# A change to a kernel

A Trainium2 kernel in Tile. Each change is traced through the code before it is run; then its result is given, and at the end why.

## The inputs

From the reference program:

~~~python
D_MODEL = 1024
BATCH = 1
SEQ = 1024
DEPTH = 1
CHUNK = 64
RET_HEADS = 4
RET_DK = 128
RET_DV = 256
RET_QK_WIDTH = RET_HEADS * RET_DK
RET_V_WIDTH = RET_HEADS * RET_DV
LRU_WIDTH = 1024
LRU_BLOCKS = 4
LRU_BLOCK = LRU_WIDTH // LRU_BLOCKS
LRU_CONV = 4
LRU_C = 8.0
LRU_MIN_RAD = 0.9
LRU_MAX_RAD = 0.999
D_FF = 3 * D_MODEL
FFN_CONV = 3
ROPE_BASE = 10000.0
RMS_EPS = 1e-6
GN_EPS = 1e-6
IN_SIZES = (RET_QK_WIDTH, RET_QK_WIDTH, RET_V_WIDTH, RET_V_WIDTH,
            LRU_WIDTH, LRU_WIDTH, D_MODEL, D_MODEL)
D_IN = sum(IN_SIZES)
SPLIT_POINTS = tuple(sum(IN_SIZES[:i + 1]) for i in range(len(IN_SIZES) - 1))
kernel_name = "chunk_causal_retention_rglru_gated_hybrid"
_drawn_inputs = setup_inputs
def setup_inputs(seed: int = 0) -> dict:
    key = jax.random.key(seed)
    ks = jax.random.split(key, 24)
    def nrm(k, shape, scale):
        return jax.random.normal(k, shape, jnp.float32) * scale
    def gain(k, shape):
        return 1.0 + 0.02 * jax.random.normal(k, shape, jnp.float32)
    x = jax.random.normal(ks[0], (BATCH, SEQ, D_MODEL), jnp.float32)
    start = jax.random.randint(ks[1], (BATCH, 1), 0, 64) * CHUNK
    positions = (start + jnp.arange(SEQ)[None, :]).astype(jnp.int32)
    u = jax.random.uniform(ks[12], (DEPTH, LRU_WIDTH), jnp.float32,
                           LRU_MIN_RAD ** 2, LRU_MAX_RAD ** 2)
    a0 = jnp.sqrt(u)
    lru_lambda = jnp.log(a0) - jnp.log1p(-a0)
    return {
        "x": x,
        "positions": positions,
        "norm1_w": gain(ks[2], (DEPTH, D_MODEL)),
        "w_in": nrm(ks[3], (DEPTH, D_MODEL, D_IN), D_MODEL ** -0.5),
        "merge_gate_b": nrm(ks[4], (DEPTH, 2, D_MODEL), 0.02),
        "ret_gn_w": gain(ks[5], (DEPTH, RET_V_WIDTH)),
        "w_ret_o": nrm(ks[6], (DEPTH, RET_V_WIDTH, D_MODEL), RET_V_WIDTH ** -0.5),
        "lru_conv_w": nrm(ks[7], (DEPTH, LRU_CONV, LRU_WIDTH), LRU_CONV ** -0.5),
        "lru_conv_b": nrm(ks[8], (DEPTH, LRU_WIDTH), 0.02),
        "lru_w_r": nrm(ks[9], (DEPTH, LRU_BLOCKS, LRU_BLOCK, LRU_BLOCK), LRU_BLOCK ** -0.5),
        "lru_b_r": nrm(ks[10], (DEPTH, LRU_BLOCKS, LRU_BLOCK), 0.02),
        "lru_w_i": nrm(ks[11], (DEPTH, LRU_BLOCKS, LRU_BLOCK, LRU_BLOCK), LRU_BLOCK ** -0.5),
        "lru_b_i": nrm(ks[13], (DEPTH, LRU_BLOCKS, LRU_BLOCK), 0.02),
        "lru_lambda": lru_lambda,
        "w_lru_o": nrm(ks[14], (DEPTH, LRU_WIDTH, D_MODEL), LRU_WIDTH ** -0.5),
        "w_out": nrm(ks[15], (DEPTH, D_MODEL, D_MODEL), D_MODEL ** -0.5),
        "norm2_w": gain(ks[16], (DEPTH, D_MODEL)),
        "ffn_w_up": nrm(ks[17], (DEPTH, D_MODEL, 2 * D_FF), D_MODEL ** -0.5),
        "ffn_conv_w": nrm(ks[18], (DEPTH, FFN_CONV, D_FF), FFN_CONV ** -0.5),
        "ffn_conv_b": nrm(ks[19], (DEPTH, D_FF), 0.02),
        "ffn_w_down": nrm(ks[20], (DEPTH, D_FF, D_MODEL), D_FF ** -0.5),
        "norm_f_w": gain(ks[21], (D_MODEL,)),
    }
def setup_inputs(seed=0):
    import zlib
    import numpy as np
    out = dict(_drawn_inputs(seed))
    spreads = {}
    factors = {'norm1_w': 3.523,
     'merge_gate_b': 8.0,
     'ret_gn_w': 7.903,
     'lru_conv_b': 9.326,
     'lru_b_r': 52.314,
     'lru_b_i': 39.811,
     'norm2_w': 12.268,
     'ffn_conv_b': 17.492,
     'norm_f_w': 7.543}
    for name, (base, spread) in spreads.items():
        noise = np.random.default_rng([zlib.crc32(name.encode()), seed]).standard_normal(out[name].shape)
        drawn = base * np.exp(spread * noise) if base else spread * noise
        out[name] = __import__('jax').numpy.asarray(drawn.astype(out[name].dtype))
    for name, factor in factors.items():
        out[name] = (out[name] * factor).astype(out[name].dtype)
    return out
~~~

## The kernel

This version passes the check below. Parts that the changes do not touch are left out, as marked.

~~~python
import heapq
import math
import sys
from collections import deque
from contextlib import contextmanager
import numpy as np
import concourse.bass as bass
import concourse.tile as tile
from concourse import mybir
from concourse._compat import with_exitstack
F32 = mybir.dt.float32
F32R = mybir.dt.float32r
# ... lines 13 to 15 left out
P = 128
D = 1024
T = 1024
KT = 8
TH = 512
# ... lines 21 to 23 left out
_PARAMS = [
    ("norm1_w", 8), ("norm2_w", 8), ("merge_gate_b", 16), ("ret_gn_w", 8),
# ... lines 26 to 36 left out
def _consts():
    c = np.zeros((P, NCONST), np.float64)
    c[:, C_INVF] = np.tile((10000.0 ** (-(np.arange(64) / 64.0))).astype(np.float32), 2)
    i = np.arange(P)
# ... lines 41 to 51 left out
    c[:, C_ID:C_ID + P] = np.eye(P)
# ... lines 53 to 60 left out
def _turn_pieces(scale):
    from fractions import Fraction
    pi = Fraction(314159265358979323846264338327950288419716939937510, 10 ** 50)
    t = Fraction(scale) / (2 * pi)
# ... lines 65 to 67 left out
    for b in (12, 24, 36):
        v = Fraction(math.floor(lo * 2 ** b), 2 ** b)
        out.append(float(v))
        lo -= v
    return out
class VT:
    __slots__ = ("kind", "shape", "dt", "acc", "real", "slot", "left", "plan", "end", "name", "whole", "tracked", "w",
                 "alt")
    def __init__(self, kind, shape, dt, name):
        self.kind, self.shape, self.dt, self.name = kind, shape, dt, name
        self.acc = []
# ... lines 79 to 82 left out
        self.w = math.prod(shape[1:]) // TH if kind == "u" else 1
# ... lines 84 to 116 left out
class Fixed:
    __slots__ = ("real", "shape", "acc", "tracked", "whole", "kind", "dt")
    def __init__(self, real, shape, tracked=True):
        self.real, self.shape, self.tracked = real, tuple(shape), tracked
        self.acc = []
        self.whole = False
        self.kind = self.dt = None
class Ref:
    __slots__ = ("base", "ops", "shape", "box", "dims")
    def __init__(self, base, ops=(), shape=None, box=None, dims=()):
        self.base, self.ops = base, ops
        self.shape = tuple(base.shape) if shape is None else shape
        self.box, self.dims = box, dims
    def __getitem__(self, idx):
# ... lines 131 to 134 left out
        if box is None:
            box, dims = tuple((0, n) for n in self.shape), tuple(range(len(self.shape)))
        box, keep = list(box), []
        for d, (n, i) in enumerate(zip(self.shape, t)):
            a, b = (i, i + 1) if not isinstance(i, slice) else i.indices(n)[:2]
            if isinstance(i, slice):
                shape.append(b - a)
            if box:
                o = box[dims[d]][0]
                box[dims[d]] = (o + a, o + b)
                if isinstance(i, slice):
                    keep.append(dims[d])
# ... lines 147 to 155 left out
    def rearrange(self, pat, **kw):
        return Ref(self.base, self.ops + (("rearrange", pat, kw),), self.shape, self.box or ())
    def view(self, f, n=None):
        return Ref(self.base, self.ops + (("view", f),), self.shape if n is None else (self.shape[0], n), self.box or ())
# ... lines 160 to 203 left out
class Prog:
# ... lines 205 to 210 left out
        self.after = []
        self.floor = -1e9
        self.hold = 0.0
    def add(self, eng, how, args, kw, line):
# ... lines 215 to 220 left out
        for k, v in kw.items():
            if isinstance(v, Ref):
                (outs if k == "accum_out" else ins).append(v)
# ... lines 224 to 227 left out
        for b, box, w in both:
            if isinstance(b, VT) and b not in uses:
                uses.append(b)
            for q, qw, qbox in b.acc:
                if (w or qw) and _hit(b.whole, box, qbox):
                    if q.eng == "PE" and o.eng == "PE":
# ... lines 234 to 238 left out
        for b, box, w in both:
            if w:
                if b.whole and o.eng == "PE":
                    b.acc = [x for x in b.acc if x[0].eng != "PE"]
                else:
                    b.acc = [x for x in b.acc if x[0] is o or not _covers(b.whole, box, x[2])]
            b.acc.append((o, w, box))
        for q in self.after:
            pred[q.i] = max(pred.get(q.i, 0), q.lat)
        self.after = []
        o.pred, o.uses, o.succ = [(self.ops[i], l) for i, l in pred.items()], uses, []
        for q, l in o.pred:
            q.succ.append((o, l))
        if how == "matmul" and self.side is None:
# ... lines 253 to 255 left out
        if o.eng == "PE":
            self.t += o.occ
        self.ops.append(o)
        return o
    def cost(self, o, how, n, outs, ins, args, kw):
        ps = any(r.psum for r in ins)
# ... lines 262 to 267 left out
        elif o.eng == "PE":
            if how == "transpose":
                o.occ, o.lat = 108, 330
            elif args[1].dt is F32R:
# ... lines 272 to 274 left out
        elif o.eng == "DVE":
            if how in ("tensor_scalar", "tensor_copy", "memset") and not ps and not any(r.psum for r in outs):
# ... lines 277 to 288 left out
        elif o.eng == "ACT":
# ... lines 290 to 292 left out
            extra = (60 if scal else 0) + (20 if func is not None else 0)
            o.occ, o.lat = c + (52 if ps else 95) + extra, c + (195 if ps else 230) + extra
# ... lines 295 to 303 left out
    def prune(self):
        live = set()
        for o in reversed(self.ops):
            outs = [o.args[0]] + [v for k, v in o.kw.items() if k == "accum_out"]
            if o.eng == "PE" or any(isinstance(r.base, Fixed) for r in outs) or any(q.i in live for q, _ in o.succ):
# ... lines 309 to 316 left out
    def plan(self):
        ops = self.ops
        asap = [0.0] * len(ops)
        for o in ops:
            t = o.pos if o.eng == "PE" and not o.side else 0.0
# ... lines 322 to 328 left out
        def push(o):
            latest = le[o.i]
            if o.eng == "PE" and not o.side:
                latest = o.pos
            else:
# ... lines 334 to 337 left out
                elif o.slack is not None:
# ... lines 339 to 355 left out
    def run(self, caps):
# ... lines 357 to 359 left out
        for o in self.ops:
            if o.eng != "PE" and all(v.kind == "u" for v in o.uses):
                o.bias = self.JITTER * rng.random()
        for _ in range(self.ROUNDS):
# ... lines 364 to 368 left out
            if best is None or self.span < best[0]:
# ... lines 370 to 378 left out
    def blame(self):
        seen, end = set(), 0.0
        for o in self.order:
            if o.eng != "PE":
# ... lines 383 to 387 left out
            for _ in range(12):
                if o.eng != "PE" and o.i not in seen and o.start - o.ready > self.STALL:
                    seen.add(o.i)
                    o.bias += min(o.start - o.ready, self.URGE)
                q, l = max(o.pred, key=lambda x: x[0].start + x[1], default=(None, 0))
                if q is None or q.eng == "PE" and not q.side:
                    break
                o = q
    def forward(self, caps):
# ... lines 397 to 424 left out
        ready = {"DVE": [], "ACT": [], "SP": [], "POOL": [], "PE": []}
        main = deque(o for o in ops if o.eng == "PE" and not o.side)
        soon = {e: [] for e in ready}
        events = []
        for o in ops:
            o.ready = o.hold
            if nleft[o.i] == 0 and not (o.eng == "PE" and not o.side):
# ... lines 432 to 445 left out
        def can(o, t):
            if o.dma and self.AHEAD <= len(lands) < self.FIRST and lands[-self.AHEAD] > t:
                return False
            need = [v for v in o.uses if v.slot is None]
# ... lines 450 to 465 left out
        def start(o, t):
# ... lines 467 to 473 left out
            if o.dma:
                dma_free = max(t + 700, dma_free) + o.dma / 262144 * self.TILE
                lat = max(dma_free + self.LAND - t, 2300.0)
                if o.eng == "SP" and len(lands) < self.FIRST:
                    lands.append(t + lat)
# ... lines 479 to 481 left out
            order.append(o)
            n += 1
            o.allocs = [v for v in o.uses if v.slot is None]
# ... lines 485 to 504 left out
            for q, l in o.succ:
                q.ready = max(q.ready, t + l + lat - o.lat + (self.MARGIN if q.eng == "PE" and q.side else 0.0))
                nleft[q.i] -= 1
                if nleft[q.i] == 0:
                    if not (q.eng == "PE" and not q.side):
# ... lines 510 to 512 left out
            if o.eng == "PE" and not o.side:
# ... lines 514 to 517 left out
        while n < total:
# ... lines 519 to 521 left out
            if not events:
                left = [o for o in ops if o.start is None]
# ... lines 524 to 529 left out
            for e in ("PE", "ACT", "DVE", "SP", "POOL"):
# ... lines 531 to 535 left out
                pick, key, seen, held = None, 1e18, 0, []
                while ready[e] and seen < self.LOOK:
                    k, i = heapq.heappop(ready[e])
                    held.append((k, i))
# ... lines 540 to 544 left out
                    seen += 1
# ... lines 546 to 549 left out
                mine = main[0] if e == "PE" and main else None
                if mine is not None and nleft[mine.i] == 0 and mine.ready <= t and can(mine, t):
                    if pick is None or key > mine.pos + self.EAGER:
                        pick = mine
                        main.popleft()
                for k, i in held:
                    if pick is None or i != pick.i:
                        heapq.heappush(ready[e], (k, i))
                if pick is not None:
# ... lines 559 to 577 left out
    def emit(self, engines, make, behind):
        at, sent = {}, []
        for o in self.order:
# ... lines 581 to 584 left out
            for r in (*o.args, *o.kw.values()):
                if isinstance(r, Ref) and any(k[0] == "alias" for k in r.ops) and r.base.alt is None:
# ... lines 587 to 591 left out
            if o.dma and o.eng == "SP" and len(sent) < self.FIRST:
                if len(sent) >= self.AHEAD:
                    behind(inst, sent[-self.AHEAD])
                sent.append(inst)
SMALL = (("par", (P, NPAR)), ("cst", (P, NCONST)), ("st", (P, 16)), ("nst", (P, 7, 8)), ("lt", (P, 2, 8)),
         ("state0", (P, 256)), ("state1", (P, 256)), ("bst", (P, 4, 6)),
         ("mv", (P, 4, 2)), ("rs", (P, 3, 4)), ("rowt", (P, T)),
         ("ones", (P, 1)), ("rcol", (P, 2, 32)), ("rrow", (P, 2, 32)))
PRE = (0, 0, 4, 2)
HALVED = ("w2", "w3", "u0", "u1")
SPILL = (("row", (2, 1, T)), ("og", (KT, P, T)), ("u", (KT, P, T)), ("y", (KT, P, T)), ("sg", (2, KT, P, T)), ("t1", (KT, P, T)),
         ("x1", (T, D)), ("xb", (KT, P, T)), ("td", (3, 4, 2, P, 2, TH)), ("to", (2, 4, 2, P, 2, TH)), ("ff", (3, 8, P, 2, 4, P)), ("rot", (4, P, T)),
         ("ss", (sum(PRE), 2, 2, P, T)), ("v", (2, KT, P, TH)),
         ("kt", (HEADS, 2, 4, P, P)), ("ot", (HEADS, 2, 4, P, 2, P)))
# ... lines 606 to 625 left out
TEARLY = 6000.0
# ... lines 627 to 633 left out
FLAT, PAIR, QUAD = (P, 2 * TH), (P, 2, TH), (P, 2, 2, TH)
class Job:
    def __init__(self, src, op, emit, done=None, post=None, fast=True, pre=None, js=(0, 1, 2, 3), shape=FLAT,
# ... lines 637 to 640 left out
def record(prog, fx):
    V, S, G, PE, SY = (Engine(prog, n) for n in ("DVE", "ACT", "POOL", "PE", "SP"))
    par, cst, st, nst, lt = (fx[n] for n in ("par", "cst", "st", "nst", "lt"))
    rst, bst, mv, rs = fx["rst"], fx["bst"], fx["mv"], fx["rs"]
    row_d, og_d, u_d, y_d, sg_d, t1_d, x1_d, xb_d, td_d, to_d, ff_d, rot_d, ss_d, v_d, kt_d, ot_d = (
        fx[n + "_d"] for n in ("row", "og", "u", "y", "sg", "t1", "x1", "xb", "td", "to", "ff", "rot", "ss", "v", "kt", "ot"))
    x, positions, normf, w_in, w_v, w_ro, w_lo, w_out, w_up, w_dn, w_gate, out, xt = (
        fx[n] for n in ("x", "positions", "normf", "w_in", "w_v", "w_ro", "w_lo", "w_out", "w_up", "w_dn", "w_gate", "out", "xt"))
    ident = cst[:, C_ID:C_ID + P]
    def get(name, shape=(P, TH), dt=F32):
        return Ref(VT("u", shape, dt, name))
    def sm():
        return Ref(VT("sm", (P, P), F32, "sc"))
    def bank(kind="g"):
        return Ref(VT(kind, (P, TH), F32, kind))
    def pc(name, i):
        return par[:, PCOL[name] + i:PCOL[name] + i + 1]
    def cut(t, h):
        if h is None:
            return t
        return t[:, h] if len(t.shape) == 3 else t[:, TH * h:TH * h + TH]
# ... lines 662 to 664 left out
    def within(slack, side=False):
        was = prog.slack, prog.side
        prog.slack, prog.side = slack, side
        yield
        prog.slack, prog.side = was
# ... lines 670 to 675 left out
    def blocks(jb):
        raw, blk, sums = {}, {}, []
        def load(m):
            if m not in raw:
# ... lines 680 to 683 left out
                else:
                    raw[m] = get("wr", FLAT)
                    SY.dma_start(raw[m], jb.src(m))
            return raw[m]
        def both(a, b, t, here=False):
            hi, lo = split(t, "w", here)
            blk[a], blk[b] = (hi, lo, 0), (hi, lo, TH)
        def block(nm):
            if nm in blk:
                return blk[nm]
            if nm in ("A11", "A12") or not jb.fast:
# ... lines 695 to 698 left out
                else:
                    both(f"A{m + 1}1", f"A{m + 1}2", load(m), not jb.fast or jb.pres is not None)
            elif jb.pres is not None:
# ... lines 702 to 705 left out
                else:
                    i = int(nm[1])
                    p, done = jb.pres
                    if done:
                        v, t = get("wh", FLAT, F32R), get("wr", FLAT, F32R)
                        SY.dma_start(v.bitcast(F32), p[i // 2, 0])
                        SY.dma_start(t.bitcast(F32), p[i // 2, 1])
                        for c, n in ((0, nm), (TH, f"S{i + 1}")):
                            blk[n] = v, t, c
                    else:
                        t = get("wr", FLAT)
                        SY.dma_start(t, p[i // 2, 0])
                        both(nm, f"S{i + 1}", t, True)
            elif nm == "S1":
                r1, r2 = load(0), load(1)
                s = get("ws", FLAT)
                V.tensor_add(cut(s, 0), cut(r2, 0), cut(r2, 1))
                V.tensor_add(cut(s, 1), cut(s, 0), cut(r1, 0))
                sums.append(s)
# ... lines 725 to 736 left out
    def advance(budget):
        budget *= max(1, len(back))
        while back and budget > 0:
            prog.floor = 60000.0
            with within(SLACK, True):
                c = next(back[0], None)
            prog.floor = -1e9
            if c is None:
# ... lines 745 to 750 left out
    def after(jb):
        g = jb.post() if jb.post is not None else None
        if g is not None:
            back.append(g)
        count[0] += 1
        if todo and count[0] >= PRE_AT and (count[0] - PRE_AT) % PRE_STEP == 0:
            back.append(presum(*todo.pop(0)))
    def mm_std(group):
        made = [(blocks(jb), [get("ua", jb.shape), get("ub", jb.shape)]) for jb in group]
        for h in range(2):
            for jb, (block, d) in zip(group, made):
                ps = [bank(), bank()]
                for k in range(KT):
                    o = jb.op[f"B{k // 4 + 1}{h + 1}", k % 4]
                    for m in range(2):
                        hi, lo, c0 = block(f"A{m + 1}{k // 4 + 1}")
                        c = slice(c0 + 128 * (k % 4), c0 + 128 * (k % 4) + 128)
                        for i, (a, b) in enumerate(PASSES):
                            PE.matmul(ps[m], (hi, lo)[a][:, c], o[b], start=k == 0 and i == 0,
                                      stop=k == 7 and i == 2)
                        if jb.fine and h == 0 and k == 0 and m == 0:
                            prog.side = None
                            for _ in range(DUM):
                                PE.matmul(warm[1][:, 0:P], warm[0], warm[0], start=True, stop=True)
# ... lines 775 to 777 left out
                for m in range(2):
                    with within(3000.0):
                        jb.emit(m, h, ps[m], d[m], 1.0)
                        if h == 1 and jb.done is not None:
# ... lines 782 to 784 left out
    def mm_fast(jb):
# ... lines 786 to 788 left out
        def prod(ps, an, bn, first):
            hi, lo, c0 = block(an)
            n = 0
            for j in jb.js:
                c = slice(c0 + 128 * j, c0 + 128 * j + 128)
                o = jb.op[bn, j]
                for a, b in PASSES:
                    PE.matmul(ps, (hi, lo)[a][:, c], o[b], start=first and n == 0, stop=n == 11,
# ... lines 797 to 799 left out
        def keep(ps, m, h, scale=1.0):
            with within(1200.0):
                S.activation(cut(d[m], h), ps, AF.Copy, scale=scale)
        def total(ps, m, h):
            u = cut(d[m], h)
            with within(1200.0):
                (V.tensor_sub if m else V.tensor_add)(u, u, ps)
        def second():
            prod(Y, "A12", "B21", False)
            with within(1500.0):
                jb.emit(0, 0, Y, d[0], 1.0)
        prod(X, "A11", "B11", True)
        with within(1200.0):
            S.activation(Y, X, AF.Copy)
# ... lines 814 to 819 left out
        if jb.pre is not None:
            with within(3000.0):
# ... lines 822 to 825 left out
        if jb.pre is not None:
            with within(3000.0):
# ... lines 828 to 834 left out
        with within(3000.0):
# ... lines 836 to 842 left out
        with within(3000.0):
# ... lines 844 to 848 left out
        with within(3000.0):
            if jb.done is not None:
                jb.done(0, d[0])
        prod(X, "A22", "T4", False)
        with within(1500.0):
            jb.emit(1, 0, X, d[1], -1.0)
            if jb.done is not None:
# ... lines 856 to 860 left out
    def run(jobs, lead=0):
        jobs = deque(jobs)
        while jobs:
            jb = jobs.popleft()
            if jb.fast:
                steps = mm_fast(jb)
                if lead and jobs:
                    more = mm_fast(jobs.popleft())
                    for _ in range(lead):
                        next(steps)
                        next(more)
# ... lines 872 to 878 left out
            while jobs and not jobs[0].fast and jobs[0].op is jb.op:
                group.append(jobs.popleft())
# ... lines 881 to 893 left out
    def sums_of(fetch, dst, jp):
        b = {(kh, h): fetch(f"B{kh + 1}{h + 1}", jp) for kh in range(2) for h in range(2)}
        yield 1.8
        t = get("ds", PAIR)
# ... lines 898 to 909 left out
    def presum(src, dst, halved):
# ... lines 911 to 917 left out
        r1, r2, s = get("wr", FLAT), get("wr", FLAT), get("ws", FLAT)
# ... lines 919 to 934 left out
    for kind, w, first, n in (("r", w_ro, 0, PRE[0]), ("l", w_lo, 0, PRE[1]), ("w", w_out, 0, PRE[2]),
                              ("u", w_up, STD_U, PRE[3])):
        for i in range(first, first + n):
            d, f = ss_d[len(todo)], f"{kind}{i}" in HALVED
            pre_of[kind, i] = d, f
            todo.append((pair_src(w, i), d, f))
    def sums_from(op, src):
        for i in range(4):
            for jp in range(2):
                t = get("td", PAIR)
# ... lines 945 to 952 left out
    def tsets(op, fetch, own=False):
        for jp in range(2):
            b11, b12, b21, b22 = (fetch(n, jp) for n in ("B11", "B12", "B21", "B22"))
            t1, t2 = get("ts", PAIR), get("ts", PAIR)
# ... lines 957 to 964 left out
    row, rcol, rrow = {0: fx["rowt"]}, fx["rcol"], fx["rrow"]
    def rows_of(r, side, at):
        with within(None, side):
# ... lines 968 to 972 left out
            SY.dma_start(row[0], row_d[at].to_broadcast((P, T)))
    def scaled_split(t, w, name):
        hi, lo = get(name + "h", t.shape, F32R), get(name + "l", t.shape, F32R)
        S.activation(hi, t, AF.Copy, scale=w)
        V.scalar_tensor_tensor(lo, t, w, hi.bitcast(F32), ALU.mult, ALU.subtract)
        return hi, lo
    def rescale(q, ch, name):
        t = q[ch // 2][:, ch % 2]
        V.scalar_tensor_tensor(t, t, pc(name, ch), row[0].rearrange("p (h c) -> p h c", h=2), ALU.mult, ALU.mult)
    def start_transposed():
        if UNI:
            q = {(kh, h, jp): get("xq", PAIR) for h in range(2) for kh in range(2) for jp in range(2)}
            for h in range(2):
                for k in range(KT):
                    t = q[k // 4, h, k % 4 // 2][:, k % 2]
                    SY.dma_start(t, xt[h, k])
                    S.activation(t, t, AF.Copy, scale=pc("norm1_w", k))
# ... lines 990 to 1000 left out
        q = [get("xq", QUAD) for _ in range(0 if UNI else 4)]
        for h in range(0 if UNI else 2):
            for k in range(KT):
                t = q[k // 2][:, k % 2, h]
                SY.dma_start(t, xt[h, k])
                h1u[f"B{k // 4 + 1}{h + 1}", k % 4] = scaled_split(t, pc("norm1_w", k), "h")
        prog.floor = FLOOR1
        for t in range(8):
            b = get("xs", FLAT)
            SY.dma_start(b, x[128 * t:128 * t + 128, :])
            S.activation(b, b, AF.Square, accum_out=nst[:, 0, t:t + 1])
# ... lines 1012 to 1042 left out
    def rotary_tables():
        MAGIC = 12582912.0
        pi = get("pos", (P, TH), I32)
# ... lines 1046 to 1051 left out
        def rnd(dst, src, scale=1.0):
            V.tensor_scalar(dst, src, scale, MAGIC, ALU.mult, ALU.add)
# ... lines 1054 to 1092 left out
        for i in range(0, 4 if UNI else 2, 2):
# ... lines 1094 to 1098 left out
            for hf in range(2):
                src, to = slice(64 * hf, 64 * hf + 64), slice(TH * hf, TH * hf + TH)
# ... lines 1101 to 1105 left out
    def emit_as(func=None):
        def emit(m, h, src, d, sign):
            t = cut(d, h)
            if func is not None:
                S.activation(t, src, func, scale=sign)
            elif src.psum:
                S.activation(t, src, AF.Copy, scale=sign)
# ... lines 1113 to 1121 left out
    def lru_block(n, xl):
        wr = get("wgr", PAIR)
# ... lines 1124 to 1126 left out
        xc = get("xc", (P, 2, T))
        for m in range(2):
            ch = 2 * n + m
            c, src = xc[:, m], xl[m]
            S.activation(c, src, AF.Identity, bias=pc("lru_conv_b", ch), scale=pc("lru_conv_w", 24 + ch))
            for s in (1, 2, 3):
                yield 1.2
                w = pc("lru_conv_w", 8 * (3 - s) + ch)
                V.scalar_tensor_tensor(c[:, s:], src[:, :T - s], w, c[:, s:], ALU.mult, ALU.add)
        for h in range(2):
            at = slice(TH * h, TH * h + TH)
            xs = split(xc[:, :, at], "xs")
            yield 1.2
            rr, ii, th = (get(nm, PAIR) for nm in ("lr", "li", "lth"))
            for m in range(2):
                for g, bn, t in ((0, "lru_b_r", rr), (1, "lru_b_i", ii)):
                    ps = bank("a")
                    q = 0
                    for k in range(2):
                        cs = slice(256 * k + 128 * m, 256 * k + 128 * m + 128)
                        for a, b in PASSES:
                            PE.matmul(ps, wg[a][:, g, cs], xs[b][:, k], start=q == 0, stop=q == 5)
                            q += 1
                    S.activation(t[:, m], ps, AF.Sigmoid, bias=pc(bn, 2 * n + m))
                    yield 0.8
            V.tensor_mul(ii, ii, xc[:, :, at])
            for m in range(2):
                S.activation(th[:, m], rr[:, m], AF.Tanh, scale=lhalf[:, 2 * n + m:2 * n + m + 1])
            yield 1.2
            for m in range(2):
                S.activation(rr[:, m], rr[:, m], AF.Exp, scale=lneg[:, 2 * n + m:2 * n + m + 1])
            V.scalar_tensor_tensor(rr, rr, 1.0, th, ALU.add, ALU.mult)
            S.activation(rr, rr, AF.Identity, scale=-1.0, bias=1.0)
            yield 1.5
            S.activation(th, th, AF.Sqrt)
            y = get("ly", PAIR)
# ... lines 1163 to 1167 left out
            for m in range(2):
                k = st[:, m:m + 1]
                V.tensor_tensor_scan(th[:, m], rr[:, m], ii[:, m], 0.0 if h == 0 else k, ALU.mult, ALU.add)
                if h == 0:
                    V.tensor_copy(k, th[:, m, TH - 1:TH])
# ... lines 1173 to 1180 left out
    def rotary_head(hd, qk):
        for m in range(2):
            if m == 0 or UNI:
                tab = [get("rt", FLAT) for _ in range(2)]
# ... lines 1185 to 1187 left out
            w = get("qs", FLAT)
# ... lines 1189 to 1196 left out
        for h in range(2):
# ... lines 1198 to 1206 left out
            S.activation(kd[h].rearrange("p (b a j) -> p b a j", a=4, b=4), t.rearrange("p (a b j) -> p b a j", a=4, b=4),
                         AF.Copy, scale=cst[:, C_KDEC + hd:C_KDEC + hd + 1])
            yield 0.5
    def retention_head(hd, qk):
        cur, made = 0, []
        mask = cst[:, C_MASK + 128 * hd:C_MASK + 128 * hd + 128]
        for h in range(2):
            q, k = cut(qk[0], h), cut(qk[1], h)
            for g in range(2):
                t = get("vt", (P, 2, 256))
# ... lines 1217 to 1219 left out
            for b in range(4):
# ... lines 1221 to 1226 left out
                PE.matmul(p1[:, 0:128], k[:, bs], q[:, bs], start=True, stop=True)
# ... lines 1228 to 1230 left out
                if not first:
                    prog.after = [scored]
                    PE.matmul(p2[:, 0:256], q[:, bs], rst[cur], start=True, stop=False)
                PE.matmul(p2[:, 0:256], s, v, start=first, stop=True)
                if b == 0:
                    ob[h] = get("ob", FLAT)
                o = ob[h][:, 256 * b:256 * b + 256]
                S.copy(o, p2[:, 0:256])
                if not last:
                    p3 = bank("a")
                    made.append(PE.matmul(p3[:, 0:256], kd[h][:, bs], v, start=True, stop=True))
# ... lines 1242 to 1254 left out
            for b in range(4):
                o = ob[h][:, 256 * b:256 * b + 256]
                if RNORM:
                    S.activation(o, o, AF.Identity, scale=rs[:, 1, b:b + 1], bias=rs[:, 2, b:b + 1])
# ... lines 1259 to 1262 left out
            t = get("ox", FLAT)
# ... lines 1264 to 1267 left out
    def ret_out(hd, gg):
        for m in range(2):
            o = get("oc", FLAT)
# ... lines 1271 to 1274 left out
            for i in range(4):
                g = gg[m].view(lambda a, i=i: a.rearrange("p (b r) -> p b r", b=8)[:, :, 32 * i:32 * i + 32], 256)
                V.scalar_tensor_tensor(g, o[:, 256 * i:256 * i + 256].rearrange("p (b j) -> p b j", b=8),
                                       pc("ret_gn_w", 2 * hd + m), g, ALU.mult, ALU.mult)
# ... lines 1279 to 1282 left out
    def with_row(done, func=None, bias=None):
        def then(m, t):
            V.tensor_mul(t, t, row[0])
            if func is not None:
                S.activation(t, t, func, **({} if bias is None else {"bias": bias(m)}))
            done(m, t)
        return then
    def emit_gate(which, n, scaled):
        def emit(m, h, src, d, sign):
# ... lines 1292 to 1296 left out
            S.activation(t, src, AF.Sigmoid, bias=pc("merge_gate_b", 8 * which + 2 * n + m), scale=sign)
        return emit
    def from_dram(src):
        def fetch(n, jp):
            t = get("bf", PAIR)
            k, h = 4 * (int(n[1]) - 1) + 2 * jp, int(n[2]) - 1
            SY.dma_start(t, src[k:k + 2, :, TH * h:TH * h + TH].rearrange("k p c -> p k c"))
# ... lines 1304 to 1312 left out
    def ret_o_job(n):
        g = {}
        def emit(m, h, src, d, sign):
            if m not in g:
                g[m] = get("sgl", FLAT)
# ... lines 1318 to 1321 left out
    def lru_o_job(n):
        g = {}
        q = mixq[n] = get("mix", QUAD)
        def emit(m, h, src, d, sign):
            if m not in g:
                g[m] = get("sgl", PAIR)
# ... lines 1328 to 1330 left out
        return Job(pair_src(w_lo, n), u, emit, lambda m, d: V.tensor_add(q[:, m], q[:, m], g[m]), fast=n >= STD_LO,
                   shape=PAIR, pres=pre_of.get(("l", n)))
    def values_first():
        wv = {}
        def weight(c, k):
            if (c, k) not in wv:
# ... lines 1337 to 1340 left out
                else:
                    t = get("wr", PAIR)
# ... lines 1343 to 1347 left out
        for n, (h, c) in enumerate(((0, 0), (1, 0), (1, 1), (0, 1))):
            ps = [bank() for _ in range(4)]
            for k in range(KT):
# ... lines 1351 to 1353 left out
                for i, t in order:
                    i, j = PASSES[i]
                    PE.matmul(ps[t], a[i][:, 128 * t:128 * t + 128], b[j], start=k == 0 and i + j == 0,
                              stop=k == KT - 1 and i == 1)
                    if n == 0 and k == 0 and i == 1 and t == 3:
                        prog.side = None
                        for _ in range(DUM):
                            PE.matmul(warm[1][:, 0:P], warm[0], warm[0], start=True, stop=True)
                        prog.side = False
            for t in range(4):
                with within(3000.0):
                    o, at = get("v"), 4 * h + t
                    r = nst[:, 1, at:at + 1]
                    if n < 2:
                        S.copy(o, ps[t])
                        with within(None, True):
                            V.tensor_scalar(o, o, r, None, ALU.mult)
                    else:
                        S.activation(o, ps[t], AF.Copy, scale=r)
                    SY.dma_start(v_d[c, at], o)
    jobs = []
    def add(i, emit, done=None, post=None):
        fast = len(jobs) >= STD_L
        jobs.append(Job(pair_src(w_in, i), h1 if fast or UNI else h1u, emit, done, post, fast=fast, fine=not jobs and not fast,
                        early=not UNI and fast and LEADI > 0 and len(jobs) < STD_L + 2))
    gates = [(w, n) for w in range(2) for n in range(4)]
    for what in SEQ.split():
        if what == "g":
            w, n = gates.pop(0)
            to = store(lambda m, w=w, n=n: sg_d[w, 2 * n + m])
            if UNI:
                add(16 + 4 * w + n, emit_as(),
                    with_row(to, AF.Sigmoid, lambda m, w=w, n=n: pc("merge_gate_b", 8 * w + 2 * n + m)))
            else:
                add(16 + 4 * w + n, emit_gate(w, n, len(jobs) < STD_L), to)
        elif what[0] == "y":
            n = int(what[1])
            to = store(lambda m, n=n: y_d[2 * n + m])
            if UNI:
                add(2 * n + 1, emit_as(), with_row(to, AF.Gelu_apprx_tanh))
            else:
                add(2 * n + 1, emit_as(AF.Gelu_apprx_tanh), to)
        elif what[0] == "x":
            n = int(what[1])
            add(2 * n, emit_as(), with_row(into(xl)) if UNI else into(xl), lambda n=n: lru_block(n, dict(xl)))
        else:
            hd = int(what[1])
            base = 8 + 2 * hd
            add(base, emit_as(), into(qk), lambda hd=hd: more_of(rotary_head(hd, dict(qk)), retention_head(hd, dict(qk))))
            add(base + 1, emit_as(None if UNI else AF.Silu), with_row(into(gg), AF.Silu) if UNI else into(gg),
                lambda hd=hd: ret_out(hd, dict(gg)))
    S.dma_start(par[:, 0:8], fx["params"][:, 0:8])
    one, ps = warm = sm(), bank()
    V.memset(one, 1.0)
    prog.side = None
    for _ in range(WARM):
        PE.matmul(ps[:, 0:P], one, one, start=True, stop=True)
    prog.side = False
    V.memset(st, 1.0)
    V.memset(rcol, 0.0)
    V.memset(fx["ones"], 1.0)
    S.activation(st[:, 0:1], st[:, 1:2], AF.Sqrt)
    prog.hold = 14000.0
    SY.dma_start(par[:, 8:NPAR], fx["params"][:, 8:NPAR])
    SY.dma_start(cst, fx["consts"])
    prog.hold = 0.0
    start_transposed()
    prog.hold = HOLD2
    with within(None, True):
        lru_constants()
        for _ in rotary_tables():
            pass
    prog.hold = 0.0
    values_first()
    run(jobs, LEADI)
    drain()
    operand(og, from_dram(og_d), ("B11", "B21", "B22", "B12")[:4 if STD_RO else 3])
    sums_from(og, to_d[0])
    run([ret_o_job(n) for n in range(4)])
    operand(u, from_dram(u_d), ("B11", "B21", "B22", "B12")[:4 if STD_LO else 3])
    sums_from(u, to_d[1])
    run([lru_o_job(n) for n in range(4)])
    h2, h2u = {}, {}
    x1q, x1w, x1s = {}, [], []
    def h2_steps():
        quad = of_quads(x1w)
        t1, t2 = {}, {}
        for kh in range(2):
            for jp in range(2):
                names = (("B11", "B12") if STD_U else ("B11",)) if kh == 0 else ("B21", "B22")
                for n in names:
                    put(h2, n, jp, split(quad(n, jp), "h"))
                if kh == 0:
                    t1[jp] = get("ts", PAIR)
                    V.tensor_sub(t1[jp], quad("B11", jp), quad("B12", jp))
                    put(h2, "T1", jp, split(t1[jp], "b"))
                else:
                    b12, b21, b22 = (quad(n, jp) for n in ("B12", "B21", "B22"))
                    t = t1[jp]
                    V.scalar_tensor_tensor(t, t, -1.0, b22, ALU.mult, ALU.subtract)
                    put(h2, "T2", jp, split(t, "b"))
                    V.tensor_sub(b12, b22, b12)
                    put(h2, "T3", jp, split(b12, "b", True))
                    V.scalar_tensor_tensor(t, t, -1.0, b21, ALU.mult, ALU.subtract)
                    put(h2, "T4", jp, split(t, "b", True))
                yield
    h2steps = h2_steps()
    def out_job(n):
# ... lines 1462 to 1499 stand in the diff
        V.transpose(b.view(lambda z: z.rearrange("p (c k j) -> p k c j", c=4, k=KT), FLAT[1]),
                    a.view(lambda z: z.rearrange("p (k c i) -> p k c i", k=KT, c=4), FLAT[1]))
        for i in range(4):
            SY.dma_start(x1_d[P * t:P * t + P, 256 * i:256 * i + 256].rearrange("(c i) r -> i c r", c=4),
                         b[32 * i:32 * i + 32].rearrange("i (c r) -> i c r", c=4))
    mop = {}
    operand(mop, of_quads(mixq), ("B11", "B21", "B22", "B12")[:4 if STD_W else 3], STD_W == 4)
    if STD_W < 4:
        tsets(mop, of_quads(mixq))
# ... lines 1509 to 1518 stand in the diff
    def post_ff(i, gv):
        g, kh, kk = i // 8, (i % 8) // 4, i % 4
        c, src = get("gc", FLAT), gv[0]
        S.activation(c, src, AF.Identity, bias=pc("ffn_conv_b", i), scale=pc("ffn_conv_w", 48 + i))
        for s in (1, 2):
            V.scalar_tensor_tensor(c[:, s:], src[:, :T - s], pc("ffn_conv_w", 24 * (2 - s) + i), c[:, s:],
                                   ALU.mult, ALU.add)
        S.activation(c, c, AF.Gelu_apprx_tanh)
        V.tensor_mul(c, c, gv[1])
        SY.dma_start(ff_d[g, :, :, kh, kk, :].rearrange("t p c -> p t c"), c.rearrange("p (t c) -> p t c", t=8))
    def down_of(g):
        def fetch(n, jp):
            t = get("dw", PAIR)
            k, c = 8 * g + 4 * (int(n[1]) - 1) + 2 * jp, int(n[2]) - 1
            SY.dma_start(t, w_dn[k:k + 2, :, TH * c:TH * c + TH].rearrange("k p c -> p k c"))
            return t
        return fetch
    def emit_row(m, h, src, d, sign):
        t = cut(d, h)
        S.copy(t, src)
        V.tensor_mul(t, t, cut(row[0], h))
    def up_job(i):
        gv = {}
        def post():
            with within(6000.0):
                post_ff(i, gv)
            if TURN0 <= i < TURN0 + 8:
                with within(TURNSLACK, True):
                    turn(i - TURN0)
            if i in DOWN_AT:
                g, jp = divmod(DOWN_AT.index(i), 2)
                return sums_of(down_of(g), td_d[g], jp)
        plain = False
        return Job(pair_src(w_up, i), h2u if plain else h2, emit_row if plain else emit_as(),
                   with_row(into(gv)) if UNU else into(gv), post, fast=i >= STD_U, early=i < STD_U + 2 and not UNU, pres=pre_of.get(("u", i)),
                   late=LATE2 > 0 and UNU and i < 2)
    run([up_job(i) for i in range(FF // P)], LEADU)
    drain()
    def rows(t, m):
        return slice(512 * m + 128 * t, 512 * m + 128 * t + 128)
    def down_job(g, t):
        x1, fin = {}, set()
        def fetch(m):
            if m not in x1:
                x1[m] = get("x1", FLAT)
                SY.dma_start(x1[m], x1_d[rows(t, m), :])
            return x1[m]
        def pre(m, h, d):
            V.tensor_add(cut(d, h), cut(d, h), cut(fetch(m), h))
        def emit(m, h, src, d, sign):
            if src.psum:
                (V.tensor_add if sign > 0 else V.tensor_sub)(cut(d, h), cut(fetch(m), h), src)
            if g < 2:
                return
            j = bank("a")
            a, b, v, w, y, z = (nst[:, i, 2 + m:3 + m] for i in range(6))
            S.activation(j, cut(d, h), AF.Square, accum_out=a if h == m else b)
            if h == m:
                V.tensor_scalar(a, a, 1.0 / D, EPS, ALU.mult, ALU.add)
            else:
                S.activation(w, b, AF.Sqrt, bias=a, scale=1.0 / D)
                V.scalar_tensor_tensor(v, b, 1.0 / D, a, ALU.mult, ALU.add)
                V.reciprocal(y, w)
                V.scalar_tensor_tensor(w, y, v, y, ALU.mult, ALU.mult)
                V.scalar_tensor_tensor(z, w, -3.0, y, ALU.add, ALU.mult)
            V.tensor_mul(cut(d, h), cut(d, h), cut(nf, h))
        def done(m, d):
            if g < 2:
                SY.dma_start(x1_d[rows(t, m), :], d)
                return
            z = nst[:, 5, 2 + m:3 + m]
            for c in (m, 1 - m):
                o, to = cut(d, c), out[rows(t, m), TH * c:TH * c + TH]
                if c == m:
                    S.activation(o, o, AF.Copy, scale=z)
                else:
                    V.tensor_scalar(o, o, z, None, ALU.mult)
                (S if c == m and t == 3 else SY).dma_start(to, o)
        return Job(lambda m: ff_d[g, 4 * m + t].rearrange("p k j c -> p (k j c)"), dop[g], emit, done, pre=pre)
    dop = [{} for _ in range(3)]
    for g in range(3):
        operand(dop[g], down_of(g), ("B11", "B21", "B22"))
        sums_from(dop[g], td_d[g])
        if g == 2:
            nf = get("nf", FLAT)
            SY.dma_start(nf, normf.to_broadcast((P, D)))
# ... lines 1605 to 1607 left out
def tile_trunk_layer(ctx, tc, x, positions, params, consts, normf, w_in, w_v, w_ro, w_lo,
                     w_out, w_up, w_dn, w_gate, xt, out):
    nc = tc.nc
    pool = ctx.enter_context(tc.tile_pool(name="sb", bufs=1))
    pps = ctx.enter_context(tc.tile_pool(name="ps", bufs=1, space=bass.MemoryType.PSUM))
    pdr = ctx.enter_context(tc.tile_pool(name="dr", bufs=1, space=bass.MemoryType.DRAM))
    fx = {}
    for n, shape in SMALL:
        fx[n] = Ref(Fixed(pool.tile(list(shape), F32, tag=n, name=n), shape))
    fx["rst"] = [fx.pop("state0"), fx.pop("state1")]
    for n, shape in SPILL:
        fx[n + "_d"] = Ref(Fixed(pdr.tile(list(shape), F32, tag=n, name=n + "_d"), shape))
    for n, a in (("x", x), ("positions", positions), ("params", params), ("consts", consts), ("normf", normf),
                 ("w_in", w_in), ("w_v", w_v), ("w_ro", w_ro), ("w_lo", w_lo), ("w_out", w_out), ("w_up", w_up),
                 ("w_dn", w_dn), ("w_gate", w_gate), ("xt", xt), ("out", out)):
        fx[n] = Ref(Fixed(a, a.shape, False))
    base = -(-nc._sbuf_addr_for_side("left") // 64) * 64
    nc.alloc_sbuf_tensor("arena", (P, CAPS["u"] * TH), F32, align_bytes=64)
    prog = Prog()
    record(prog, fx)
    prog.run(CAPS)
    count = {}
    def make(v, dt=None):
        dt = dt or v.dt
        name = v.name if dt is v.dt else v.name + "r"
        count[name] = count.get(name, 0) + 1
        if v.kind == "u":
            return nc.alloc_sbuf_tensor_at(f"{name}_{count[name]}", list(v.shape), dt, offset=base + v.slot * TH * 4).ap()
        p = pps if v.whole else pool
        return p.tile(list(v.shape), v.dt, tag=f"{v.kind}{v.slot}", name=f"{name}_{count[name]}")
    def behind(inst, first):
        tc.add_manual_dep(inst.ins, first.ins.name,
                          mybir.DependencyInfo(mybir.DependencyClass.Sync, mybir.DependencyReason.DATA),
                          reason="the loads that PE needs first are not to share the queues with all others")
    with tc.manual_schedule():
        prog.emit({"DVE": nc.vector, "ACT": nc.scalar, "POOL": nc.gpsimd, "PE": nc.tensor, "SP": nc.sync}, make, behind)
def _pairs(w, cols):
    s = np.stack([w[:, np.asarray(c)] for c in cols]).reshape(len(cols), 2, 4, P, 2, P)
    return np.ascontiguousarray(s.transpose(0, 4, 3, 1, 2, 5)).reshape(len(cols), 2, P, 8 * P)
def _layout(inputs):
# ... lines 1648 to 1654 left out
    for n in range(8):
        cols.append(5120 + 256 * n + ar(256))
    blk = [256 * n + ar(256) for n in range(4)]
    up = [np.concatenate([128 * i + ar(128), FF + 128 * i + ar(128)]) for i in range(FF // P)]
    perm = ar(D).reshape(4, KT, 32).transpose(1, 0, 2).ravel()
    for n in ("norm1_w", "norm2_w"):
        a[n] = a[n].reshape(-1)[perm]
    xt, w_in, w_up = a["x"][0].T[perm], a["w_in"][0][perm], a["ffn_w_up"][0][perm]
    par = np.concatenate([a[n].reshape(-1, P).T for n, _ in _PARAMS], axis=1)
    gate = np.stack([a["lru_w_r"][0], a["lru_w_i"][0]], axis=1)
    gate = gate.reshape(4, 2, 2, P, 256).transpose(0, 1, 3, 2, 4).reshape(4, 2, P, 512)
    c = np.ascontiguousarray
    return {
# ... lines 1668 to 1673 left out
        "w_v": c(w_in[:, 1024:2048].reshape(4, 2, P, 2, TH).transpose(3, 0, 2, 1, 4)),
# ... lines 1675 to 1677 left out
        "xt": c(xt.reshape(KT, P, 2, TH).transpose(2, 0, 1, 3)),
        "w_up": _pairs(w_up, up),
        "w_dn": c(a["ffn_w_down"][0].reshape(FF // P, P, D)),
# ... lines 1681 to 1694 left out
~~~

## The check

Each version is built for the chip and then run in the instruction-level simulator with its race detector on. The run must end, and the outputs must be finite and agree with the reference within bounds. A version can fail by a data race, a semaphore race, a deadlock, NaN or inf, wrong values, a read of memory that it has not written, or a refusal by the build. The simulator fills memory that was never written with NaN and refuses most reads of bytes that still belong to an earlier tile. Tile gives a tile its slot at its first write; tiles of one tag take their slots in the order in which the code first writes them, while other ready work may be reordered; a deadlock over slots is found when the kernel is built.

## Change 1, to the kernel above

~~~diff
--- before.py
+++ after.py
@@ -1462,38 +1462,32 @@
         q = x1q[n] = get("x1q", QUAD)
         seen = set()
         def emit(m, h, src, d, sign):
+            k = 2 * n + m
+            if not x1s:
+                x1s.append(get("x1s", PAIR))
+            if not seen:
+                x1w.append(get("x1w", QUAD) if n == 3 else q)
             if m not in seen:
                 seen.add(m)
-                SY.dma_start(q[:, m], xt[:, 2 * n + m].rearrange("h p c -> p h c"))
-            t = q[:, m] if h is None else q[:, m, h]
+                SY.dma_start(q[:, m], xt[:, k].rearrange("h p c -> p h c"))
+            t = q[:, m, h]
             (V.tensor_add if sign > 0 else V.tensor_sub)(t, t, src)
+            with within(TEARLY, True):
+                SY.dma_start(xb_d[k, :, TH * h:TH * h + TH], t)
+                acc = x1s[0][:, h]
+                z = get("x1z") if h in x1s[1:] else acc
+                S.activation(z, t, AF.Square)
+                if h in x1s[1:]:
+                    V.tensor_add(acc, acc, z)
+                x1s.append(h)
+            with within(TEARLY + 2000.0):
+                S.activation(x1w[n][:, m, h], t, AF.Copy, scale=pc("norm2_w", k))
         def done(m, d):
-            if m == 0:
-                x1w.append(get("x1w", QUAD) if n == 3 else q)
-            if n < 3:
-                if m == 1:
-                    with within(TEARLY, True):
-                        squares(n)
-                    with within(TEARLY + 2000.0):
-                        for i in range(2):
-                            S.activation(q[:, i], q[:, i], AF.Copy, scale=pc("norm2_w", 2 * n + i))
-                        next(h2steps)
-                return
-            S.activation(x1w[n][:, m], q[:, m], AF.Copy, scale=pc("norm2_w", 2 * n + m))
             if m == 1:
-                next(h2steps)
+                with within(TEARLY + 2000.0):
+                    next(h2steps)
         return Job(pair_src(w_out, n), mop, emit, done, fast=n < 4 - STD_W, js=(0, 1, 3, 2), shape=PAIR,
                    pres=pre_of.get(("w", n)))
-    def squares(n):
-        q = x1q[n]
-        SY.dma_start(xb_d[2 * n:2 * n + 2].rearrange("m p c -> p m c"), q.rearrange("p m h c -> p m (h c)"))
-        for m in range(2):
-            t = get("x1s", FLAT)
-            S.activation(t, q[:, m].rearrange("p h c -> p (h c)"), AF.Square)
-            if x1s:
-                V.tensor_add(x1s[0], x1s[0], t)
-            else:
-                x1s.append(t)
     def turn(t):
         a, b = get("x1t", FLAT), get("x1r", FLAT)
         SY.dma_start(a.rearrange("p (k i) -> p k i", k=KT), xb_d[:, :, P * t:P * t + P].rearrange("k p i -> p k i"))
@@ -1509,10 +1503,9 @@
     run([out_job(n) for n in range(4)], LEAD)
     drain()
     with within(TSLACK, True):
-        squares(3)
         a, r, v, ps = nst[:, 0, 0:8], nst[:, 4, 0:8], nst[:, 5, 0:8], bank("a")[:, 0:8]
         for t in range(8):
-            PE.matmul(ps[:, t:t + 1], x1s[0][:, P * t:P * t + P], fx["ones"], start=True, stop=True)
+            PE.matmul(ps[:, t:t + 1], x1s[0][:, t // 4, P * (t % 4):P * (t % 4) + P], fx["ones"], start=True, stop=True)
         V.tensor_scalar(v, ps, 1.0 / D, EPS, ALU.mult, ALU.add)
         rstd_of(r, v, a)
     rows_of(nst[:, 4, :], True, 1)
~~~

### Trace

1. The diff in order.
 - `emit` of `out_job`: sets `k = 2 * n + m`, creates `x1s[0]` as PAIR (P,2,TH), and appends to `x1w` at the job's first emit instead of in `done`. It drops the `h is None` branch.
 - `emit`, per half: a DMA into `xb_d[k, :, TH*h:...]`, a Square into `x1s[0][:, h]` or a new `x1z` (P,TH), an add, and a scaled copy into `x1w[n][:, m, h]`.
 - `done`: only `next(h2steps)` at m == 1.
 - `squares` and its call `squares(3)` are removed.
 - The eight `ones` matmuls index `x1s[0][:, t // 4, P * (t % 4):...]`.

2. Does emit ever arrive with h None, so that `q[:, m, h]` breaks? `mm_std` runs `for h in range(2)`. The printed fast calls are `jb.emit(0, 0, Y, ...)` and `jb.emit(1, 0, X, ...)`. The other two calls of `mm_fast` are left out. `down_job` goes through the same `mm_fast`, and its emit writes `cut(d, h)` into `j = bank("a")`, which is 512 columns wide. A None there would give 1024 columns and choose `b` for both halves, leaving `a` unwritten. Real halves are therefore what that path delivers, unless the unseen lines branch by job. The printed lines point to h in {0, 1}.

3. Is each (m, h) emitted exactly once, with the complete product? A second call would count the square twice and scale twice. `emit_gate` applies `AF.Sigmoid` to `src` with `scale=sign`, and `emit_as(AF.Gelu_apprx_tanh)` is nonlinear too. Both are right only on a full sum, once per half. The same generator serves `out_job`, so `t` is the final x + product after its single add or sub. Four calls per job, sixteen in all.

4. The accumulator by hand. At n=0, (0,0): `x1s` is empty, so it becomes [acc]. `x1s[1:]` is [], z = acc[:,0], Square writes the 512 columns, and 0 is appended. The first h=1 call finds 1 absent from `x1s[1:]`, writes acc[:,1] and appends 1. Every later call, for example n=1 (1,1), takes a fresh `x1z`, squares into it and adds to acc[:,1]. The last, n=3, adds to its half likewise. Eight channels reach each half: one direct and seven added. `x1s[1:]` holds only integers, so no Ref is compared. Both halves are fully written before the matmuls.

5. `x1w` ordering. `if not seen` is tested before `seen.add(m)`, so exactly one append per job takes place, before `x1w[n]` is used in the same call. With LEAD, `next(steps)` precedes `next(more)`, so at equal positions job 0 emits before job 1. Standard groups iterate in job order. Index n therefore finds its own entry: q0, q1, q2, and a fresh QUAD at 3. The tail of `run` is left out, but nothing printed swaps the pair.

6. The in-place scaling for n < 3 is the sharpest hazard: ScalarE overwrites `q[:, m, h]` while the DMA to `xb_d` and Square must see the unscaled values. Recorded order is add, DMA read, Square read, scaled copy. `Prog.add` pairs each access with earlier ones when `(w or qw) and _hit(...)`, so the copy gets predecessors on both reads. Emission follows that order, and Tile then places the waits, including the full DMA completion. The Trainium skill's DMA page says that only the full semaphore count means that the transfer is done; such a wait comes with a tracked read and write of one tensor. The slack values are priorities, not permission to cross an edge.
 Could a half-wide copy touch a half that is still being loaded? `SY.dma_start(q[:, m], xt[:, k]...)` writes both halves, and it precedes the first add on that m. When (m,1) is emitted later, its half has not been scaled by (m,0), whose box is h=0 only. This closes by boxes.

7. For n=3, `q` remains unscaled and `x1w[3]` is separate. Who writes all of it? The copies for (0,0), (0,1), (1,0) and (1,1) cover [2,2,512]. `done(1)` follows `emit(1, 0, X, d[1], -1.0)` in the fast path and h == 1 in the standard path, by which time all four halves are recorded. Then `next(h2steps)` reads them. Its generator has four yields and receives four calls. Step n takes kh = n//2, jp = n%2, the quad of the same index as before. The in-place `V.tensor_sub(b12, b22, b12)` at n=2 touches quad 0, whose square and spill readers were recorded at n=0.

8. The DRAM spill. `xb_d[k, :, TH*h:TH*h+TH]` is (P,512) from t (P,512). k runs 0..7 and h 0..1, covering KT x P x T. `turn` reads `xb_d[:, :, P*t:...]` and is first recorded from `up_job`, after `drain()`. All sixteen writes precede it as tracked accesses of one tensor. Nothing is left unwritten.

9. The statistics matmuls. For t=3: half 0, columns 384:512. For t=4: half 1, columns 0:128. For t=7: half 1, columns 384:512. These are tokens 128t..128t+127, since the xt layout puts token TH*h + c in half h. The operand is (P,128) F32 in SBUF and `ones` is (P,1); the output column is `ps[:, t:t+1]`, as before. Each is a single `start=True, stop=True`. The Trainium skill's PSUM page says that `first_mm` clears only bits, so earlier columns keep their data.

10. Legality and the remaining engines. Square and Copy read SBUF and write SBUF on ScalarE. The per-partition scale `pc("norm2_w", k)` is (P,1). The VectorE add `acc, acc, z` is SBUF only. All new operands start at partition 0, so no quadrant mismatch arises. PE gains no side matmul in `emit`, and `within` restores slack and side on leaving.

11. Space. `x1s` as PAIR has w = 1024//512 = 2, the same as one FLAT; `x1z` has w = 1 where the old temporary had 2. `x1w` for n=3 may be needed slightly earlier. CAPS and the slot search are left out, so the total cannot be formed. Peak demand changes little, and a scheduler dead end is not indicated.

12. Weighing. The riskiest new access is the in-place scaled copy over `q[:, m, h]`, closed by the predecessor test in `Prog.add` against the recorded DMA and Square reads. Residual doubt lies in the unseen emit calls and the arena packing. The forecast is that the outputs agree with the reference.

Verdict before the run: it passes the check (chance of passing: 84 in 100).

### Result

The version passed the check.

## Why change 1 passed

A near version read memory that it had not written, or went out of bounds:

~~~text
RuntimeError: Attempt to read data for sbuf tensor x1s_1_6806 (id: 969) accessed memory that's potentially conflicting with
  - wrr_73_6471 (line 1626, id: 907)
~~~

From that version to this one:

~~~diff
--- before.py
+++ after.py
@@ -1475,8 +1475,10 @@
             with within(TEARLY, True):
                 SY.dma_start(xb_d[k, :, TH * h:TH * h + TH], t)
-                z = get("x1z") if k else x1s[0][:, h]
+                acc = x1s[0][:, h]
+                z = get("x1z") if h in x1s[1:] else acc
                 S.activation(z, t, AF.Square)
-                if k:
-                    V.tensor_add(x1s[0][:, h], x1s[0][:, h], z)
+                if h in x1s[1:]:
+                    V.tensor_add(acc, acc, z)
+                x1s.append(h)
             with within(TEARLY + 2000.0):
                 S.activation(x1w[n][:, m, h], t, AF.Copy, scale=pc("norm2_w", k))
~~~

The most fragile place is the first touch of each half of `x1s[0]`. A half must be written by a Square before any `V.tensor_add` reads it. The printed code does not fix which channel reaches half 1 first: the fast path ends with `jb.emit(1, 0, X, d[1], -1.0)`, its middle calls are left out, and `run` can interleave two jobs.

This version keys the choice to the half itself. `z = get("x1z") if h in x1s[1:] else acc` sends the first Square of a half straight into `acc`. The add runs only under `if h in x1s[1:]`, and `x1s.append(h)` follows it, so any order works.

The near version tested `if k:`. Any call with k above 0 that reached a half before channel 0 squared into `x1z` and then read an unwritten `x1s[0][:, h]`. The message names a read of `x1s_1_6806` that meets bytes of `wrr_73_6471`, an earlier tile in that space. It gives neither half nor channel; half 1, reached first by (1,1) or by the next job, is likely. The rule that decides is write before read per half: it comes from the check's rules and the message, and the code's membership test satisfies it.

The trace in hindsight. Step 4 decided it: the first call on a half is recognised by the half, not by channel. It never asked whether a channel other than 0 can come first, and step 12 ranked the in-place copy above this risk. Step 6 is false at "When (m,1) is emitted later": for m = 1 the printed fast path emits (1,0) last, so (1,1) comes earlier. The separate boxes of the two halves still keep that step's conclusion. Steps 2, 5 and 11 leaned on left-out lines: the middle emit calls, the tail of `run`, and the capacities. The pass settles these for the build and the simulator; a chip run is not run.

To carry over. When an accumulator starts by overwriting and is moved into per-half callbacks, check that "first" is decided per half in recorded order and not by a channel number that another call may precede.
